# Operand and weight layout in SBUF, the issue order of the split-precision matmuls, and removal of the unused paired-half path

A Trainium2 kernel in Tile, reviewed for correctness before it was run.

## The reference

~~~python
import math
import jax, jax.numpy as jnp
from jax import lax
import numpy as np
D_MODEL = 2048
BATCH = 1
SEQ = 256
DEPTH = 2
N_A = DEPTH // 2
N_B = DEPTH - N_A
N_META = 16
CONV_WIDTH = 3
HEAD_DIM = 128
N_HEADS = D_MODEL // HEAD_DIM
D_FF = ((8 * D_MODEL // 3 + 255) // 256) * 256
BLOCK = 128
PAD = BLOCK - N_META
EPS = 1e-6
NEG = -1e30
kernel_name = "yoco_shortconv_forgetting_attn_meta"
def rms_norm(x, g):
    xf = x.astype(jnp.float32)
    y = xf * lax.rsqrt(jnp.mean(xf * xf, axis=-1, keepdims=True) + EPS)
    return (y * g.astype(jnp.float32)).astype(x.dtype)
def short_conv_mixer(xn, w_in, conv_w, w_out):
    L = xn.shape[1]
    b_gate, c_gate, h = jnp.split(xn @ w_in, 3, axis=-1)
    u = jnp.pad(c_gate * h, ((0, 0), (CONV_WIDTH - 1, 0), (0, 0)))
    conv = sum(u[:, j:j + L, :] * conv_w[j] for j in range(CONV_WIDTH))
    return (b_gate * conv) @ w_out
def swiglu(xn, w_gu, w_down):
    g, u = jnp.split(xn @ w_gu, 2, axis=-1)
    return (jax.nn.silu(g) * u) @ w_down
def shared_kv(h, kv_norm, w_kv, k_norm, w_f, b_f):
    Bsz, L, _ = h.shape
    xn = rms_norm(h, kv_norm)
    k, v = jnp.split(xn @ w_kv, 2, axis=-1)
    k = rms_norm(k.reshape(Bsz, L, N_HEADS, HEAD_DIM), k_norm)
    v = v.reshape(Bsz, L, N_HEADS, HEAD_DIM)
    log_f = jax.nn.log_sigmoid((xn @ w_f + b_f).astype(jnp.float32))
    pad4 = ((0, 0), (PAD, 0), (0, 0), (0, 0))
    k = jnp.pad(k, pad4)
    v = jnp.pad(v, pad4)
    c = jnp.cumsum(jnp.pad(log_f, ((0, 0), (PAD, 0), (0, 0))), axis=1)
    return k, v, jnp.transpose(c, (0, 2, 1))
def forgetting_attention(xn, w_q, q_norm, w_o, k, v, c):
    Bsz, L, _ = xn.shape
    Lp = k.shape[1]
    q = rms_norm((xn @ w_q).reshape(Bsz, L, N_HEADS, HEAD_DIM), q_norm)
    q = jnp.pad(q, ((0, 0), (PAD, 0), (0, 0), (0, 0)))
    scale = 1.0 / math.sqrt(HEAD_DIM)
    kpos = jnp.arange(Lp)
    def block(i):
        start = i * BLOCK
        qb = lax.dynamic_slice_in_dim(q, start, BLOCK, axis=1)
        cq = lax.dynamic_slice_in_dim(c, start, BLOCK, axis=2)
        s = jnp.einsum('bqhd,bkhd->bhqk', qb, k).astype(jnp.float32) * scale
        s = s + (cq[..., :, None] - c[..., None, :])
        qpos = start + jnp.arange(BLOCK)
        mask = (kpos[None, :] <= qpos[:, None]) & (kpos[None, :] >= PAD)
        s = jnp.where(mask, s, NEG)
        p = jax.nn.softmax(s, axis=-1).astype(v.dtype)
        return jnp.einsum('bhqk,bkhd->bqhd', p, v)
    o = lax.map(block, jnp.arange(Lp // BLOCK))
    o = jnp.transpose(o, (1, 0, 2, 3, 4)).reshape(Bsz, Lp, N_HEADS * HEAD_DIM)[:, PAD:]
    return o @ w_o
def setup_inputs(seed: int = 0) -> dict:
    key = jax.random.key(seed)
    ks = jax.random.split(key, 24)
    D, F, H, Dh = D_MODEL, D_FF, N_HEADS, HEAD_DIM
    nrm = lambda k, shape, s: jax.random.normal(k, shape, jnp.float32) * s
    gain = lambda k, shape: 1.0 + nrm(k, shape, 0.02)
    out_s = 0.5 / math.sqrt(DEPTH)
    return {
        "x": nrm(ks[0], (BATCH, SEQ, D), 1.0),
        "meta": nrm(ks[1], (N_META, D), 1.0),
        "a_norm": gain(ks[2], (N_A, D)),
        "a_w_in": nrm(ks[3], (N_A, D, 3 * D), D ** -0.5),
        "a_conv": nrm(ks[4], (N_A, CONV_WIDTH, D), CONV_WIDTH ** -0.5),
        "a_w_out": nrm(ks[5], (N_A, D, D), D ** -0.5 * out_s),
        "kv_norm": gain(ks[6], (D,)),
        "w_kv": nrm(ks[7], (D, 2 * H * Dh), D ** -0.5),
        "k_norm": gain(ks[8], (Dh,)),
        "w_f": nrm(ks[9], (D, H), D ** -0.5),
        "b_f": 3.0 + nrm(ks[10], (H,), 0.5),
        "b_norm": gain(ks[11], (N_B, D)),
        "b_w_q": nrm(ks[12], (N_B, D, H * Dh), D ** -0.5),
        "b_q_norm": gain(ks[13], (N_B, Dh)),
        "b_w_o": nrm(ks[14], (N_B, H * Dh, D), D ** -0.5 * out_s),
        "ffn_norm": gain(ks[15], (DEPTH, D)),
        "ffn_w_gu": nrm(ks[16], (DEPTH, D, 2 * F), D ** -0.5),
        "ffn_w_down": nrm(ks[17], (DEPTH, F, D), F ** -0.5 * out_s),
    }
def reference(x, meta, a_norm, a_w_in, a_conv, a_w_out, kv_norm, w_kv, k_norm, w_f, b_f,
              b_norm, b_w_q, b_q_norm, b_w_o, ffn_norm, ffn_w_gu, ffn_w_down):
    Bsz = x.shape[0]
    meta_b = jnp.broadcast_to(meta.astype(x.dtype)[None], (Bsz, N_META, D_MODEL))
    h = jnp.concatenate([meta_b, x], axis=1)
    k = v = c = None
    for layer in range(DEPTH):
        if layer < N_A:
            h = h + short_conv_mixer(rms_norm(h, a_norm[layer]), a_w_in[layer],
                                     a_conv[layer], a_w_out[layer])
        else:
            if layer == N_A:
                k, v, c = shared_kv(h, kv_norm, w_kv, k_norm, w_f, b_f)
            j = layer - N_A
            h = h + forgetting_attention(rms_norm(h, b_norm[j]), b_w_q[j], b_q_norm[j],
                                         b_w_o[j], k, v, c)
        h = h + swiglu(rms_norm(h, ffn_norm[layer]), ffn_w_gu[layer], ffn_w_down[layer])
    return h[:, N_META:, :]
_drawn_inputs = setup_inputs
def setup_inputs(seed=0):
    import zlib
    import numpy as np
    out = dict(_drawn_inputs(seed))
    spreads = {}
    factors = {'a_norm': 4.59,
     'kv_norm': 47.873,
     'k_norm': 53.11,
     'w_f': 3.758,
     'b_norm': 59.705,
     'b_q_norm': 56.218,
     'ffn_norm': 26.143,
     'b_f': 28.552}
    for name, (base, spread) in spreads.items():
        noise = np.random.default_rng([zlib.crc32(name.encode()), seed]).standard_normal(out[name].shape)
        drawn = base * np.exp(spread * noise) if base else spread * noise
        out[name] = __import__('jax').numpy.asarray(drawn.astype(out[name].dtype))
    for name, factor in factors.items():
        out[name] = (out[name] * factor).astype(out[name].dtype)
    return out
~~~

## The kernel before

This version passed the check below.

~~~python
import math
from contextlib import ExitStack
import concourse.bass as bass
import concourse.tile as tile
from concourse import mybir
from concourse.masks import make_identity
from concourse._compat import with_exitstack
F32 = mybir.dt.float32
F32R = mybir.dt.float32r
I32 = mybir.dt.int32
AF = mybir.ActivationFunctionType
ALU = mybir.AluOpType
P = 128
NM = 16
S = 256
T = NM + S
D = 2048
KT = D // P
F = 5632
FT = F // P
H = 16
EPS = 1e-6
NEG = -1e30
SCALE = 1.0 / math.sqrt(128.0)
ALL = slice(0, T)
REAL = slice(NM, T)
RAW_BUFS = 4
SPLIT_BUFS = 4
XROW = 640
XLO = 320
WPAD, XPAD, BPAD = 40, 48, 8
@with_exitstack
def kernel_body(ctx, tc, x, meta, a_norm, a_w_in, a_conv, a_w_out, kv_norm, w_kv,
                     k_norm, w_f, b_f, b_norm, b_w_q, b_q_norm, b_w_o, ffn_norm,
                     ffn_w_gu, ffn_w_down, out):
    nc = tc.nc
    V, A, G, PE = nc.vector, nc.scalar, nc.gpsimd, nc.tensor
    const = ctx.enter_context(tc.tile_pool(name="const", bufs=1))
    wpool = ctx.enter_context(tc.tile_pool(name="wpool", bufs=1))
    xpool = ctx.enter_context(tc.tile_pool(name="xpool", bufs=1))
    work = ctx.enter_context(tc.tile_pool(name="work", bufs=1))
    wpool.tile([P, WPAD], F32, name="wpad")
    xpool.tile([P, XPAD], F32R, name="xpad")
    psum = ctx.enter_context(tc.tile_pool(name="psum", bufs=8, space=bass.MemoryType.PSUM))
    dram = ctx.enter_context(tc.tile_pool(name="dram", bufs=1, space=bass.MemoryType.DRAM))
    uid, late, pp, bpool = [0], [], [], []
    LATE = {"khi", "klo", "vhi", "vlo", "qhi", "qlo", "pst", "vst", "v3", "c3", "bias", "ck", "sqh", "sql"}
    def nm(s):
        uid[0] += 1
        return f"{s}_{uid[0]}"
    def wt(tag, shape, dt=F32, bufs=1):
        pool = late[0] if tag in LATE else work
        return pool.tile(shape, dt, tag=tag, name=nm(tag), bufs=bufs)
    def ps(tag):
        return psum.tile([P, 512], F32, tag="ps", name=nm(tag), bufs=8)
    panels, slabs, hooks = [], [], {}
    def add_panel(src, cut, mms, posts):
        j = len(panels)
        panels.append((src, cut))
        for s in range(2):
            slabs.append({"panel": j, "half": s, "mm": mms[s], "post": list(posts[s])})
        return len(slabs) - 2
    raw_t, split_t = {}, {}
    def load(i):
        if i >= len(slabs):
            return
        src, cut = panels[slabs[i]["panel"]]
        s = slabs[i]["half"]
        raw_t[i] = wpool.tile([P, 4, 256], F32, tag="raw", name=nm("raw"), bufs=RAW_BUFS)
        nc.sync.dma_start(raw_t[i], src[:, 4 * s:4 * s + 4, :] if cut == "a"
                          else src[:, :, 256 * s:256 * s + 256])
    def split(i):
        if i >= len(slabs):
            return
        part = raw_t.pop(i)
        hi = wpool.tile([P, 4, 256], F32R, tag="whi", name=nm("whi"), bufs=SPLIT_BUFS)
        lo = wpool.tile([P, 4, 256], F32R, tag="wlo", name=nm("wlo"), bufs=SPLIT_BUFS)
        A.activation(hi, part, AF.Copy)
        V.tensor_tensor(out=lo, in0=part, in1=hi.bitcast(F32), op=ALU.subtract)
        split_t[i] = (hi, lo)
        load(i + RAW_BUFS)
    def mm3(acc, whi, wlo, xhi, xlo, first, last):
        PE.matmul(acc, whi, xhi, start=first, stop=False)
        PE.matmul(acc, whi, xlo, start=False, stop=False)
        PE.matmul(acc, wlo, xhi, start=False, stop=last)
    def product(acc, cols, whi, wlo, x, first, last):
        xhi, xlo, both = x
        if both is None:
            mm3(acc[:, cols], whi, wlo, xhi, xlo, first, last)
        else:
            if first:
                PE.matmul(acc, whi, both, start=True, stop=False)
            PE.matmul(acc[:, S:2 * S], wlo, xhi, start=False, stop=False)
            if not first:
                PE.matmul(acc, whi, both, start=False, stop=last)
    def add_up4(w, col, xs, cols, post, delay=0):
        accs = {}
        for pnl in range(4):
            src = w[pnl * 512:(pnl + 1) * 512, col:col + 512].rearrange("(k p) c -> p k c", p=P)
            def mk(s, pnl=pnl):
                def mm(hi, lo):
                    xl = xs()
                    for m in range(2):
                        if pnl == 0:
                            accs[2 * s + m] = ps("acc")
                        for k in range(4):
                            product(accs[2 * s + m], cols, hi[:, k, m * P:(m + 1) * P],
                                    lo[:, k, m * P:(m + 1) * P], xl[4 * pnl + k],
                                    pnl == 0 and k == 0, pnl == 3 and k == 3)
                return mm
            i = add_panel(src, "b", [mk(0), mk(1)], [[], []])
        for s in range(2):
            done = lambda s=s: [post(m, accs[m]) for m in (2 * s, 2 * s + 1)]
            if delay:
                hook(i + s + delay, done)
            else:
                slabs[i + s]["post"].append(done)
    def add_up(w, col, xs, cols, post, delay=0):
        accs = []
        first = None
        for pnl in range(2):
            src = w[pnl * 1024:(pnl + 1) * 1024, col:col + 256].rearrange("(k p) c -> p k c", p=P)
            def mk(s, pnl=pnl):
                def mm(hi, lo):
                    k0 = pnl * 8 + s * 4
                    if k0 == 0:
                        accs.extend([ps("acc"), ps("acc")])
                    xl = xs()
                    for m in range(2):
                        for k in range(4):
                            product(accs[m], cols, hi[:, k, m * P:(m + 1) * P],
                                    lo[:, k, m * P:(m + 1) * P], xl[k0 + k],
                                    k0 + k == 0, k0 + k == KT - 1)
                return mm
            posts = [[], []]
            done = [lambda: [post(m, accs[m]) for m in range(2)]]
            if pnl == 1 and not delay:
                posts[1] = done
            i = add_panel(src, "a", [mk(0), mk(1)], posts)
            if pnl == 1 and delay:
                hook(i + 1 + delay, done[0])
            if first is None:
                first = i
        return first
    def add_down(w, row, xs, cols, post, plain=16):
        first = None
        for pnl in range(4):
            src = w[row:row + 512, pnl * 512:(pnl + 1) * 512].rearrange("(k p) c -> p k c", p=P)
            accs = {}
            def mk(s, accs=accs, pnl=pnl):
                def mm(hi, lo):
                    for m in range(2):
                        xl = [x if pnl * 4 + s * 2 + m < plain else x[:2] + (None,) for x in xs()]
                        acc = accs[s, m] = ps("acc")
                        for k in range(4):
                            product(acc, cols, hi[:, k, m * P:(m + 1) * P],
                                    lo[:, k, m * P:(m + 1) * P], xl[k], k == 0, k == 3)
                return mm
            def mkpost(s, accs=accs, pnl=pnl):
                return lambda: [post(pnl * 4 + s * 2 + m, accs[s, m]) for m in range(2)]
            i = add_panel(src, "b", [mk(0), mk(1)], [[mkpost(0)], [mkpost(1)]])
            if first is None:
                first = i
        return first
    def hook(i, fn):
        hooks.setdefault(i, []).append(fn)
    ident = const.tile([P, P], F32, name="ident")
    make_identity(nc, ident)
    onesr = const.tile([P, P], F32R, name="onesr")
    ones = onesr.bitcast(F32)
    G.memset(ones, 1.0)
    epsb = const.tile([P, 1], F32, name="epsb")
    G.memset(epsb, EPS)
    small = const.tile([P, 4], F32, name="small")
    gcol = const.tile([P, P], F32, name="gcol")
    h = [const.tile([P, T], F32, name=f"h{k}") for k in range(KT)]
    AN, KVN, BN, FN, CW = 0, 16, 32, (48, 64), 80
    wps = ps("warm")
    for _ in range(7):
        PE.matmul(wps[:, 0:P], ones, ones, start=True, stop=True)
    warm = const.tile([P, 1], F32, name="warm")
    A.activation(warm, ones[:, 0:1], AF.Copy)
    state = {}
    def halves(n):
        return False
    def make_operand(key, src, gain, cols):
        k = len(state[key])
        n = cols.stop - cols.start
        both = xpool.tile([P, XROW], F32R, tag=f"x{k}", name=nm(f"x{k}"))
        at = S if halves(n) else XLO
        hi, lo = both[:, 0:n], both[:, at:at + n]
        A.activation(hi, src, AF.Copy, scale=gain)
        V.scalar_tensor_tensor(out=lo, in0=src, scalar=gain, in1=hi.bitcast(F32),
                               op0=ALU.mult, op1=ALU.subtract)
        state[key].append((hi, lo, both[:, 0:2 * n] if halves(n) else None))
    def add_square(k, src, cols, pool=False):
        if k == 0:
            state["sq"] = wt("sqacc", [P, T])
            A.activation(state["sq"][:, cols], src, AF.Square)
        else:
            t = wt("sq", [P, T], bufs=3)
            if pool:
                G.tensor_tensor(out=t[:, cols], in0=src, in1=src, op=ALU.mult)
            else:
                A.activation(t[:, cols], src, AF.Square)
            G.tensor_tensor(out=state["sq"][:, cols], in0=state["sq"][:, cols],
                            in1=t[:, cols], op=ALU.add)
    def rsqrt_dve(out, m, y2):
        V.tensor_scalar(out=out.bitcast(I32), in0=m.bitcast(I32), scalar1=-0.5,
                        scalar2=float(0x5F3759DF), op0=ALU.mult, op1=ALU.add)
        for _ in range(3):
            V.tensor_tensor(out=y2, in0=out, in1=out, op=ALU.mult)
            V.scalar_tensor_tensor(out=y2, in0=y2, scalar=-0.5, in1=m,
                                   op0=ALU.mult, op1=ALU.mult)
            V.scalar_tensor_tensor(out=out, in0=y2, scalar=1.5, in1=out,
                                   op0=ALU.add, op1=ALU.mult)
    def norm_stats(key, cols):
        acc = ps("aux")
        PE.matmul(acc[:, cols], ones, state["sq"][:, cols], start=True, stop=True)
        m, y2 = wt("tmpa", [P, T], bufs=2), wt("tmpb", [P, T], bufs=2)
        r = wt("rstd", [P, T])
        V.tensor_scalar(out=m[:, cols], in0=acc[:, cols], scalar1=1.0 / D, scalar2=EPS,
                        op0=ALU.mult, op1=ALU.add)
        rsqrt_dve(r[:, cols], m[:, cols], y2[:, cols])
        state[key] = r
    def new_hidden():
        return xpool.tile([P, 4, XROW], F32R, tag="hid", name=nm("hid"), bufs=2)
    def hidden_parts(hid, k, n):
        at = S if halves(n) else XLO
        return hid[:, k, 0:n], hid[:, k, at:at + n]
    def put_hidden(hid, k, src, n):
        hi, lo = hidden_parts(hid, k, n)
        A.activation(hi, src, AF.Copy)
        V.tensor_tensor(out=lo, in0=src, in1=hi.bitcast(F32), op=ALU.subtract)
    def hidden_view(hid, n, both=False):
        return [hidden_parts(hid, k, n) + (hid[:, k, 0:2 * n] if both else None,) for k in range(4)]
    def half_sum(acc):
        t = wt("u", [P, T + 2], bufs=3)[:, 0:S]
        A.activation(t, acc[:, S:2 * S], AF.Copy)
        V.tensor_tensor(out=t, in0=acc[:, 0:S], in1=t, op=ALU.add)
        return t
    def add_residual_halves(m, acc, late):
        if late:
            for c in range(2):
                V.tensor_tensor(out=h[m][:, REAL], in0=h[m][:, REAL],
                                in1=acc[:, c * S:(c + 1) * S], op=ALU.add)
        else:
            t = wt("u", [P, T + 2], bufs=3)[:, 0:S]
            A.activation(t, acc[:, S:2 * S], AF.Copy)
            V.tensor_tensor(out=h[m][:, REAL], in0=h[m][:, REAL], in1=acc[:, 0:S], op=ALU.add)
            G.tensor_tensor(out=h[m][:, REAL], in0=h[m][:, REAL], in1=t, op=ALU.add)
    def add_residual(m, acc, cols):
        V.tensor_tensor(out=h[m][:, cols], in0=h[m][:, cols], in1=acc[:, cols], op=ALU.add)
    start = tc.tile_pool(name="start", bufs=1)
    spool = start.__enter__()
    x0 = [spool.tile([P, 2, 512], F32, name=f"x0_{c}") for c in range(4)]
    m0 = spool.tile([NM, D], F32, name="m0")
    growa = spool.tile([16, P], F32, name="growa")
    grow = spool.tile([112, P], F32, name="grow")
    def start_loads():
        def xload(c):
            nc.sync.dma_start(x0[c], x[0, :, c * 512:(c + 1) * 512].rearrange("(b p) c -> p b c", p=P))
        xload(0)
        nc.sync.dma_start(growa, a_norm.rearrange("o (k p) -> (o k) p", p=P))
        nc.sync.dma_start(m0, meta)
        load(0)
        load(1)
        xload(1)
        load(2)
        load(3)
        xload(2)
        xload(3)
        G.dma_start(grow[0:16, :], kv_norm.rearrange("(k p) -> k p", p=P))
        G.dma_start(grow[16:32, :], b_norm.rearrange("o (k p) -> (o k) p", p=P))
        G.dma_start(grow[32:64, :], ffn_norm.rearrange("l (k p) -> (l k) p", p=P))
        G.dma_start(grow[64:112, :], a_conv.rearrange("o j (k p) -> (o j k) p", p=P))
        gp = ps("aux")
        PE.transpose(out=gp[:, 0:16], in_=growa, identity=ident[:16, :16])
        V.tensor_copy(gcol[:, 0:16], gp[:, 0:16])
        state["xa"] = []
    def start_group(c):
        for k in range(4 * c, 4 * c + 4):
            tp = ps("aux")
            o = (k % 4) * P
            PE.transpose(out=tp[:, 0:NM], in_=m0[:, k * P:(k + 1) * P], identity=ident[:NM, :NM])
            for b in range(2):
                PE.transpose(out=tp[:, NM + b * P:NM + (b + 1) * P], in_=x0[c][:, b, o:o + P],
                             identity=ident)
            make_operand("xa", tp[:, ALL], gcol[:, AN + k:AN + k + 1], ALL)
            (V.tensor_copy if k % 2 else A.copy)(h[k], tp[:, ALL])
    def start_gains():
        gp = ps("aux")
        PE.transpose(out=gp[:, 0:112], in_=grow, identity=ident[:112, :112])
        V.tensor_copy(gcol[:, 16:128], gp[:, 0:112])
    def start_squares(ks):
        for k in ks:
            add_square(k, h[k], ALL, pool=k % 4 == 3)
    def start_done():
        start.__exit__(None, None, None)
        bpool.append(ctx.enter_context(tc.tile_pool(name="bpool", bufs=1)))
        bpool[0].tile([P, BPAD], F32R, name="bpad")
        late.append(ctx.enter_context(tc.tile_pool(name="late", bufs=1)))
        pp.extend(late[0].tile([P, 512], F32R, name=t) for t in ("phi", "plo"))
        for t in pp:
            G.memset(t[:, 0:P].bitcast(F32), 0.0)
        G.dma_start(small[:, 0:1], k_norm.rearrange("(p o) -> p o", o=1))
        G.dma_start(small[:, 1:2], b_q_norm.rearrange("o p -> p o"))
        G.dma_start(small[0:H, 2:3], b_f.rearrange("(p o) -> p o", o=1))
        state["wf"] = wt("ck", [P, T])[:, 0:KT * H].rearrange("p (k c) -> p k c", k=KT)
        G.dma_start(state["wf"], w_f.rearrange("(k p) c -> p k c", p=P))
    a_in, a_out = a_w_in[0], a_w_out[0]
    def conv_phase():
        nch = 4
        hid = {}
        for c in range(nch):
            col, uu = c * 512, {}
            def post_c(m, acc, uu=uu):
                cs = wt(("cs", "sc")[m // 2], [P, T], bufs=2)
                V.tensor_tensor(out=cs, in0=acc[:, ALL], in1=state["ra"], op=ALU.mult)
                uu["c", m] = cs
            def post_h(m, acc, uu=uu, c=c):
                hs = wt("tmpa", [P, T], bufs=2)
                V.tensor_tensor(out=hs, in0=acc[:, ALL], in1=state["ra"], op=ALU.mult)
                u = wt("u", [P, T + 2], bufs=3)
                G.memset(u[:, 0:2], 0.0)
                G.tensor_tensor(out=u[:, 2:], in0=uu["c", m], in1=hs, op=ALU.mult)
                w = [gcol[:, CW + 16 * j + 4 * c + m:CW + 16 * j + 4 * c + m + 1] for j in range(3)]
                t = wt(("cv", "bias")[m // 2], [P, T], bufs=2)
                A.activation(t, u[:, 0:T], AF.Copy, scale=w[0])
                for j in (1, 2):
                    V.scalar_tensor_tensor(out=t, in0=u[:, j:j + T], scalar=w[j], in1=t,
                                           op0=ALU.mult, op1=ALU.add)
                G.tensor_tensor(out=t, in0=t, in1=state["ra"], op=ALU.mult)
                uu["v", m] = t
            def post_b(m, acc, uu=uu, c=c):
                if m == 0:
                    hid[c] = new_hidden()
                z = wt("tmpb", [P, T], bufs=2)
                V.tensor_tensor(out=z, in0=acc[:, ALL], in1=uu["v", m], op=ALU.mult)
                put_hidden(hid[c], m, z, T)
            xs = lambda: state["xa"]
            add_up4(a_in, D + col, xs, ALL, post_c, 0 if c else 2)
            if c == 0:
                hook(6, lambda: norm_stats("ra", ALL))
            add_up4(a_in, 2 * D + col, xs, ALL, post_h)
            add_up4(a_in, col, xs, ALL, post_b)
            for cc in ([c - 1] if 0 < c < nch - 1 else [c - 1, c] if c else []):
                def post_o(m, acc, cc=cc):
                    add_residual(m, acc, ALL)
                    if cc == nch - 1:
                        after_residual(m, "xf0", FN[0], ALL)
                add_down(a_out, cc * 512, lambda cc=cc: hidden_view(hid[cc], T), ALL, post_o)
    def after_residual(m, key, g, cols):
        if m == 0:
            state[key] = []
        make_operand(key, h[m][:, cols], gcol[:, g + m:g + m + 1], cols)
        add_square(m, h[m][:, cols], cols)
    def make_xb(m):
        if m == 0:
            state["xb"] = []
        hi, lo = (bpool[0].tile([P, S], F32R, tag=f"b{c}{m}", name=nm(f"b{c}{m}")) for c in "hl")
        t = wt("bias", [P, P + NM + T], bufs=2)[:, 0:S]
        gain = gcol[:, BN + m:BN + m + 1]
        A.activation(t, h[m][:, REAL], AF.Copy, scale=gain)
        A.activation(hi, t, AF.Copy)
        G.tensor_tensor(out=lo, in0=t, in1=hi.bitcast(F32), op=ALU.subtract)
        state["xb"].append((hi, lo, None))
    def ffn_phase(layer, cols, after):
        gu, dn = ffn_w_gu[layer], ffn_w_down[layer]
        nch = FT // 4
        n = cols.stop - cols.start
        pair = halves(n)
        plain = 14
        hid = {}
        xkey, rkey = f"xf{layer}", f"rf{layer}"
        for c in range(nch):
            col, uu = c * 512, {}
            def post_g(m, acc, uu=uu):
                r = state[rkey][:, cols]
                g = half_sum(acc) if pair else acc[:, cols]
                gs = wt("tmpa", [P, T], bufs=2)[:, 0:n]
                V.tensor_tensor(out=gs, in0=g, in1=r, op=ALU.mult)
                th = wt("tmpb", [P, T], bufs=2)[:, 0:n]
                A.activation(th, gs, AF.Tanh, scale=0.5)
                a = wt(("cs", "sc")[m // 2], [P, T], bufs=2)[:, 0:n]
                V.scalar_tensor_tensor(out=a, in0=th, scalar=1.0, in1=gs,
                                       op0=ALU.add, op1=ALU.mult)
                G.tensor_tensor(out=a, in0=a, in1=r, op=ALU.mult)
                uu[m] = a
            def post_u(m, acc, uu=uu, c=c):
                if m == 0:
                    hid[c] = new_hidden()
                u = half_sum(acc) if pair else acc[:, cols]
                z = wt("cv", [P, T], bufs=2)[:, 0:n]
                V.scalar_tensor_tensor(out=z, in0=uu[m], scalar=0.5, in1=u,
                                       op0=ALU.mult, op1=ALU.mult)
                put_hidden(hid[c], m, z, n)
            xs = lambda: state[xkey]
            if c == 0:
                hook(len(slabs) + 2, lambda: norm_stats(rkey, cols))
            add_up4(gu, col, xs, cols, post_g)
            add_up4(gu, F + col, xs, cols, post_u)
            for cc in ([c - 1] if 0 < c < nch - 1 else [c - 1, c] if c else []):
                def post_o(m, acc, cc=cc):
                    if pair and (cc < nch - 1 or m < plain):
                        add_residual_halves(m, acc, cc == nch - 1 and m >= plain - 2)
                    else:
                        add_residual(m, acc, cols)
                    if cc == nch - 1:
                        after(m)
                i = add_down(dn, cc * 512, lambda cc=cc: hidden_view(hid[cc], n, pair), cols,
                             post_o, plain if cc == nch - 1 else 16)
        return i
    cdram = dram.tile([H, T], F32, name="cdram")
    cq = const.tile([P, 2, H], F32, name="cq")
    def gate_mm():
        wfr = state["wf"]
        wfh, wfl = (wt(t, [P, T], F32R, bufs=2)[:, 0:KT * H].rearrange("p (k c) -> p k c", k=KT)
                    for t in ("sqh", "sql"))
        A.activation(wfh, wfr, AF.Copy)
        V.tensor_tensor(out=wfl, in0=wfr, in1=wfh.bitcast(F32), op=ALU.subtract)
        acc = ps("aux")
        for k in range(KT):
            xhi, xlo, _ = state["xkv"][k]
            mm3(acc[:H, ALL], wfh[:, k, :], wfl[:, k, :], xhi, xlo, k == 0, k == KT - 1)
        f = wt("tmpa", [P, T], bufs=2)
        V.tensor_tensor(out=f[:H], in0=acc[:H, ALL], in1=state["rkv"][:H], op=ALU.mult)
        V.tensor_scalar(out=f[:H], in0=f[:H], scalar1=small[:H, 2:3], scalar2=None, op0=ALU.add)
        e = wt("tmpb", [P, T], bufs=2)
        A.activation(e[:H], f[:H], AF.Abs)
        A.activation(e[:H], e[:H], AF.Exp, scale=-1.0)
        A.activation(e[:H], e[:H], AF.Ln, bias=1.0)
        lf = wt("cs", [P, T], bufs=2)
        V.scalar_tensor_tensor(out=lf[:H], in0=f[:H], scalar=0.0, in1=e[:H],
                               op0=ALU.min, op1=ALU.subtract)
        one = wt("cv", [P, T], bufs=2)
        G.memset(one[:H], 1.0)
        c = wt("sqacc", [P, T])
        V.tensor_tensor_scan(out=c[:H], data0=one[:H], data1=lf[:H], initial=0.0,
                             op0=ALU.mult, op1=ALU.add)
        state["cT"] = c
        nc.gpsimd.dma_start(cdram, c[:H])
    def gate_tr():
        acc = ps("aux")
        for b in range(2):
            PE.transpose(out=acc[:, b * H:(b + 1) * H],
                         in_=state["cT"][:H, NM + b * P:NM + (b + 1) * P], identity=ident[:H, :H])
        V.tensor_copy(cq.rearrange("p b h -> p (b h)"), acc[:, 0:2 * H])
    heads = {}
    QW = (slice(0, P + NM), slice(P + NM, P + NM + T))
    def head_square(d, name, raw, n):
        sq = wt("sq", [P, T], bufs=3)[:, 0:n]
        A.activation(sq, raw, AF.Square)
        hi = wt("sqh", [P, T], F32R, bufs=2)[:, 0:n]
        lo = wt("sql", [P, T], F32R, bufs=2)[:, 0:n]
        A.activation(hi, sq, AF.Copy)
        G.tensor_tensor(out=lo, in0=sq, in1=hi.bitcast(F32), op=ALU.subtract)
        d[name] = (raw, hi, lo)
    def head_norm(d, name, gain, n, tag):
        raw, sh, sl = d[name]
        acc = ps("aux")
        PE.matmul(acc[:, 0:n], onesr, sh, start=True, stop=False)
        PE.matmul(acc[:, 0:n], onesr, sl, start=False, stop=True)
        y = wt("tmpb", [P, T], bufs=2)[:, 0:n]
        t = wt("cs", [P, T], bufs=2)[:, 0:n]
        A.activation(t, acc[:, 0:n], AF.Ln, scale=1.0 / P, bias=epsb)
        A.activation(y, t, AF.Exp, scale=-0.5)
        V.scalar_tensor_tensor(out=t, in0=acc[:, 0:n], scalar=EPS * P, in1=y,
                               op0=ALU.add, op1=ALU.mult)
        V.scalar_tensor_tensor(out=t, in0=t, scalar=-0.5 / P, in1=y, op0=ALU.mult, op1=ALU.mult)
        V.scalar_tensor_tensor(out=y, in0=t, scalar=1.5, in1=y, op0=ALU.add, op1=ALU.mult)
        kn = wt("cv", [P, T], bufs=2)[:, 0:n]
        A.activation(kn, raw, AF.Copy, scale=gain)
        G.tensor_tensor(out=kn, in0=kn, in1=y, op=ALU.mult)
        hi = wt(f"{tag}hi", [P, n], F32R, bufs=2)
        lo = wt(f"{tag}lo", [P, n], F32R, bufs=2)
        A.activation(hi, kn, AF.Copy)
        G.tensor_tensor(out=lo, in0=kn, in1=hi.bitcast(F32), op=ALU.subtract)
        d[tag] = (hi, lo)
    def k_post(hd, acc):
        d = heads.setdefault(hd, {})
        kr = wt("u", [P, T + 2], bufs=3)[:, 0:T]
        V.tensor_tensor(out=kr, in0=acc[:, ALL], in1=state["rkv"], op=ALU.mult)
        head_square(d, "ksq", kr, T)
    def k_norm_stage(hd):
        head_norm(heads[hd], "ksq", small[:, 0:1], T, "k")
    def v_post(hd, acc):
        vs = wt("u", [P, T + 2], bufs=3)[:, 0:T]
        V.tensor_tensor(out=vs, in0=acc[:, ALL], in1=state["rkv"], op=ALU.mult)
        heads[hd]["vs"] = vs
    KA, KC, KB = slice(0, P), slice(P, P + NM), slice(P + NM, T)
    def stack3(dst, src, order):
        hi, again, lo = (dst[..., c:c + NM] for c in order)
        V.tensor_copy(hi, src)
        V.tensor_copy(again, hi.bitcast(F32))
        V.tensor_tensor(out=lo, in0=src, in1=hi.bitcast(F32), op=ALU.subtract)
    def v_stage(hd):
        vs = heads[hd]["vs"]
        v3 = wt("v3", [P, 3 * NM], F32R, bufs=2)
        stack3(v3, vs[:, KC], (0, NM, 2 * NM))
        acc = ps("aux")
        PE.transpose(out=acc[:, 0:P], in_=vs[:, KA], identity=ident)
        PE.transpose(out=acc[:, P:2 * P], in_=vs[:, KB], identity=ident)
        PE.transpose(out=acc[:3 * NM, 2 * P:3 * P], in_=v3.bitcast(F32), identity=ident)
        hi = wt("vhi", [P, 2, P], F32R, bufs=2)
        lo = wt("vlo", [P, 2, P], F32R, bufs=2)
        st = wt("vst", [3 * NM, P], F32R, bufs=2)
        src = acc[:, 0:2 * P].rearrange("p (a b) -> p a b", b=P)
        A.activation(hi, src, AF.Copy)
        V.tensor_tensor(out=lo, in0=src, in1=hi.bitcast(F32), op=ALU.subtract)
        A.activation(st, acc[:3 * NM, 2 * P:3 * P], AF.Copy)
        heads[hd]["v"] = (hi, lo, st)
    def q_post(hd, acc):
        qr = wt("u", [P, T + 2], bufs=3)[:, 0:S]
        V.tensor_tensor(out=qr, in0=acc[:, REAL], in1=state["rkv"][:, REAL], op=ALU.mult)
        head_square(heads[hd], "qsq", qr, S)
    def q_norm_stage(hd):
        head_norm(heads[hd], "qsq", small[:, 1:2], S, "q")
    def bias_stage(hd):
        ck = wt("ck", [P, T])
        nc.gpsimd.dma_start(ck, cdram[hd].partition_broadcast(P))
        bias = wt("bias", [P, QW[1].stop], bufs=2)
        for b in range(2):
            o = bias[:, QW[b]]
            n = QW[b].stop - QW[b].start
            G.tensor_scalar(out=o, in0=ck[:, 0:n], scalar1=-1.0, scalar2=cq[:, b, hd:hd + 1],
                            op0=ALU.mult, op1=ALU.add)
            G.affine_select(out=o, in_=o, pattern=[[-1, n]], compare_op=ALU.is_ge,
                            fill=NEG, base=NM + b * P, channel_multiplier=1)
        heads[hd]["bias"] = bias
    def scores(hd):
        d = heads[hd]
        (qh, ql), (kh, kl) = d["q"], d["k"]
        s = wt("sc", [P, QW[1].stop], bufs=2)
        for b in range(2):
            c = slice(b * P, (b + 1) * P)
            n = (S, T)[b]
            acc = ps("aux")
            mm3(acc[:, 0:n], qh[:, c], ql[:, c], kh[:, 0:n], kl[:, 0:n], True, True)
            o = s[:, QW[b]]
            V.scalar_tensor_tensor(out=o, in0=acc[:, 0:QW[b].stop - QW[b].start], scalar=SCALE,
                                   in1=d["bias"][:, QW[b]], op0=ALU.mult, op1=ALU.add)
            st = wt("sst", [P, 4], bufs=4)
            V.reduce_max(out=st[:, 0:1], in_=o, axis=mybir.AxisListType.X)
            V.tensor_scalar(out=st[:, 1:2], in0=st[:, 0:1], scalar1=-1.0, scalar2=None, op0=ALU.mult)
            A.activation(o, o, AF.Exp, bias=st[:, 1:2], accum_out=st[:, 2:3])
            V.reciprocal(st[:, 3:4], st[:, 2:3])
            A.activation(o, o, AF.Copy, scale=st[:, 3:4])
        c3 = wt("c3", [P, 2, 3 * NM], F32R, bufs=2)
        stack3(c3, s[:, P:].rearrange("p (b c) -> p b c", b=2)[:, :, 0:NM], (0, 2 * NM, NM))
        d["p"] = (s, c3)
    def p_trans(hd):
        d = heads[hd]
        s, c3 = d["p"]
        phi, plo = pp
        a1, a2 = ps("aux"), ps("aux")
        w = QW[1].start
        for j, c in enumerate((w + P + NM, 0, w)):
            PE.transpose(out=a1[:, j * P:(j + 1) * P], in_=s[:, c:c + P], identity=ident)
        for b in range(2):
            PE.transpose(out=a2[:3 * NM, b * P:(b + 1) * P], in_=c3[:, b].bitcast(F32), identity=ident)
        A.activation(phi[:, P:], a1[:, 0:3 * P], AF.Copy)
        V.tensor_tensor(out=plo[:, P:], in0=a1[:, 0:3 * P], in1=phi[:, P:].bitcast(F32),
                        op=ALU.subtract)
        pst = wt("pst", [3 * NM, S], F32R)
        A.activation(pst, a2[:3 * NM, 0:S], AF.Copy)
        d["pst"] = pst
    ohid = {}
    def pv(hd):
        d = heads[hd]
        vh, vl, vst = d["v"]
        phi, plo = pp
        acc = ps("aux")
        o = acc[:, 0:S]
        mm3(o, vh[:, 0], vl[:, 0], phi[:, S:], plo[:, S:], True, False)
        mm3(o, vh[:, 1], vl[:, 1], phi[:, 0:S], plo[:, 0:S], False, False)
        PE.matmul(o, vst, d["pst"], start=False, stop=True)
        if hd % 4 == 0:
            ohid[hd // 4] = new_hidden()
        put_hidden(ohid[hd // 4], hd % 4, o, S)
    def attn_phase():
        wq, wo = b_w_q[0], b_w_o[0]
        def attn_hooks(i, g, d=0):
            a, b = 2 * g, 2 * g + 1
            hook(i + d + 1, lambda: scores(a))
            hook(i + d + 1, lambda: v_stage(a))
            hook(i + d + 2, lambda: scores(b))
            hook(i + d + 2, lambda: v_stage(b))
            hook(i + d + 4, lambda: p_trans(a))
            hook(i + d + 6, lambda: pv(a))
            hook(i + d + 6, lambda: p_trans(b))
            hook(i + d + (7 if g == 7 else 8), lambda: pv(b))
        def add_wo(c):
            def post_o(m, acc):
                add_residual(m, acc, REAL)
                if c == 3:
                    after_residual(m, "xf1", FN[1], REAL)
            return add_down(wo, c * 512, lambda: hidden_view(ohid[c], S), REAL, post_o)
        xkv, xb = (lambda: state["xkv"]), (lambda: state["xb"])
        for g in range(8):
            def add_q():
                return add_up(wq, g * 256, xb, REAL, lambda m, acc, g=g: q_post(2 * g + m, acc))
            if g == 0:
                hook(len(slabs) + 2, lambda: norm_stats("rkv", ALL))
            i = add_up(w_kv, g * 256, xkv, ALL, lambda m, acc, g=g: k_post(2 * g + m, acc),
                       0 if g else 1)
            e = 0 if g else 3
            if g > 0:
                attn_hooks(i, g - 1, 3 if g == 1 else 0)
                j = add_q()
            add_up(w_kv, D + g * 256, xkv, ALL, lambda m, acc, g=g: v_post(2 * g + m, acc))
            if g == 0:
                j = add_q()
                for q in range(8):
                    hook(i + 3 + q // 2 * 2, lambda q=q: [make_xb(2 * q), make_xb(2 * q + 1)])
                hook(i + 5, lambda: tc.keep_in_program_order(
                    A.preload_act_table_set("natural_log_exp_and_others")))
                hook(i + 9, gate_mm)
                hook(i + 13, gate_tr)
            hook(i + e + 5, lambda g=g: k_norm_stage(2 * g))
            hook(i + e + 6, lambda g=g: k_norm_stage(2 * g + 1))
            hook(j + 5, lambda g=g: q_norm_stage(2 * g))
            hook(j + 6, lambda g=g: q_norm_stage(2 * g + 1))
            hook(i + (11 if g else 13), lambda g=g: bias_stage(2 * g))
            hook(i + (12 if g else 14), lambda g=g: bias_stage(2 * g + 1))
            if g in (2, 4):
                add_wo(g // 2 - 1)
        i = add_wo(2)
        attn_hooks(i, 7)
        add_wo(3)
    fin = {}
    def final_post(m):
        fin[m] = True
    def final_tr(mts):
        n = len(mts) * P
        o = wpool.tile([P, 4, 256], F32, tag="raw", name=nm("raw"), bufs=RAW_BUFS)
        o = o.rearrange("p a b -> p (a b)")[:, 0:2 * n].rearrange("p (b c) -> p b c", b=2)
        for b in range(2):
            acc = ps("aux")
            for j, m in enumerate(mts):
                PE.transpose(out=acc[:, j * P:(j + 1) * P],
                             in_=h[m][:, NM + b * P:NM + (b + 1) * P], identity=ident)
            (A.copy if b else V.tensor_copy)(o[:, b], acc[:, :n])
        c = mts[0] * P
        nc.sync.dma_start(out[0, :, c:c + n].rearrange("(b p) c -> p b c", p=P), o)
    conv_phase()
    ffn_phase(0, ALL, lambda m: after_residual(m, "xkv", KVN, ALL))
    attn_phase()
    i = ffn_phase(1, REAL, final_post)
    for q in range(8):
        hook(min(i + q + 1, i + 7), lambda q=q: final_tr([2 * q, 2 * q + 1]))
    start_loads()
    start_group(0)
    split(0)
    split(1)
    split(2)
    extra = {0: [lambda: start_group(1)],
             1: [lambda: start_group(2)],
             2: [lambda: start_squares(range(0, 8))],
             3: [lambda: start_group(3)],
             4: [lambda: start_squares(range(8, 16)), start_gains],
             5: [start_done]}
    look = SPLIT_BUFS - 1
    for i in range(len(slabs)):
        slabs[i]["mm"](*split_t.pop(i))
        for fn in extra.get(i, []):
            fn()
        split(i + look)
        for fn in slabs[i]["post"] + hooks.get(i, []):
            fn()
_INS = ["x", "meta", "a_norm", "a_w_in", "a_conv", "a_w_out", "kv_norm", "w_kv", "k_norm",
        "w_f", "b_f", "b_norm", "b_w_q", "b_q_norm", "b_w_o", "ffn_norm", "ffn_w_gu", "ffn_w_down"]
_OUTS = [((1, S, D), "float32")]
def kernel(**inputs):
    import numpy as _np
    import concourse.bacc as _bacc
    import concourse.tile as _tile
    from concourse import mybir as _mybir
    from concourse.bass_utils import run_bass_kernel_spmd as _run
    nc = _bacc.Bacc("TRN2", target_bir_lowering=False, num_devices=1)
    arrays, args = {}, []
    for name in _INS:
        a = _np.ascontiguousarray(inputs[name])
        arrays[f"in_{name}_dram"] = a
        args.append(nc.dram_tensor(f"in_{name}_dram", a.shape, _mybir.dt.from_np(a.dtype),
                                   kind="ExternalInput").ap())
    for i, (shape, dtype) in enumerate(_OUTS):
        dt = _mybir.dt.from_np(_np.dtype(dtype))
        args.append(nc.dram_tensor(f"out_{i}_dram", shape, dt, kind="ExternalOutput").ap())
    with _tile.TileContext(nc, schedule_with_timeline_sim=True) as tc:
        kernel_body(tc, *args)
    r = _run(nc, [arrays], core_ids=[0])
    return r.results[0]["out_0_dram"]
~~~

## The change

The change sets where the hi and lo parts of activations and weights start in SBUF. Activation rows shrink to 592 elements, their 256-column operands get an offset that depends on `k`, and weight rows used with 272-column operands are spaced 272 apart. It moves the four-tile K loop into `product`, which for full-width work issues all hi·hi terms, then hi·lo, then lo·hi. It also drops the `halves`/`both` path, which was permanently off, so each operand becomes a plain `(hi, lo)` pair.

~~~diff
--- before.py
+++ after.py
@@ -25,11 +25,15 @@
 ALL = slice(0, T)
 REAL = slice(NM, T)
 RAW_BUFS = 4
 SPLIT_BUFS = 4
-XROW = 640
+XROW = 592
 XLO = 320
-WPAD, XPAD, BPAD = 40, 48, 8
+WROW = 272
+WPAD, XPAD, BPAD = 40, 64, 56
+def row(k, n):
+    at = 0 if n == T else (48 - 16 * k) % 64
+    return at, at + (XLO if n == T else S)
 @with_exitstack
 def kernel_body(ctx, tc, x, meta, a_norm, a_w_in, a_conv, a_w_out, kv_norm, w_kv,
                      k_norm, w_f, b_f, b_norm, b_w_q, b_q_norm, b_w_o, ffn_norm,
                      ffn_w_gu, ffn_w_down, out):
@@ -53,13 +57,13 @@
         return pool.tile(shape, dt, tag=tag, name=nm(tag), bufs=bufs)
     def ps(tag):
         return psum.tile([P, 512], F32, tag="ps", name=nm(tag), bufs=8)
     panels, slabs, hooks = [], [], {}
-    def add_panel(src, cut, mms, posts):
+    def add_panel(src, cut, mms, posts, cols):
         j = len(panels)
         panels.append((src, cut))
         for s in range(2):
-            slabs.append({"panel": j, "half": s, "mm": mms[s], "post": list(posts[s])})
+            slabs.append({"panel": j, "half": s, "wide": cols == ALL, "mm": mms[s], "post": list(posts[s])})
         return len(slabs) - 2
     raw_t, split_t = {}, {}
     def load(i):
         if i >= len(slabs):
@@ -72,28 +76,29 @@
     def split(i):
         if i >= len(slabs):
             return
         part = raw_t.pop(i)
-        hi = wpool.tile([P, 4, 256], F32R, tag="whi", name=nm("whi"), bufs=SPLIT_BUFS)
-        lo = wpool.tile([P, 4, 256], F32R, tag="wlo", name=nm("wlo"), bufs=SPLIT_BUFS)
+        n = WROW if slabs[i]["wide"] else 256
+        hi, lo = (wpool.tile([P, 4 * WROW], F32R, tag=t, name=nm(t), bufs=SPLIT_BUFS)[:, 0:4 * n]
+                  .rearrange("p (k c) -> p k c", c=n)[:, :, 0:256] for t in ("whi", "wlo"))
         A.activation(hi, part, AF.Copy)
         V.tensor_tensor(out=lo, in0=part, in1=hi.bitcast(F32), op=ALU.subtract)
         split_t[i] = (hi, lo)
         load(i + RAW_BUFS)
     def mm3(acc, whi, wlo, xhi, xlo, first, last):
         PE.matmul(acc, whi, xhi, start=first, stop=False)
         PE.matmul(acc, whi, xlo, start=False, stop=False)
         PE.matmul(acc, wlo, xhi, start=False, stop=last)
-    def product(acc, cols, whi, wlo, x, first, last):
-        xhi, xlo, both = x
-        if both is None:
-            mm3(acc[:, cols], whi, wlo, xhi, xlo, first, last)
+    def product(acc, cols, hi, lo, m, xl, first, last):
+        c = slice(m * P, (m + 1) * P)
+        if cols == ALL:
+            order = [(hi, 0, k) for k in range(4)] + [(hi, 1, k) for k in range(4)]
+            order += [(lo, 0, k) for k in range(4)]
         else:
-            if first:
-                PE.matmul(acc, whi, both, start=True, stop=False)
-            PE.matmul(acc[:, S:2 * S], wlo, xhi, start=False, stop=False)
-            if not first:
-                PE.matmul(acc, whi, both, start=False, stop=last)
+            order = [(w, part, k) for k in range(4) for w, part in ((hi, 0), (hi, 1), (lo, 0))]
+        for j, (w, part, k) in enumerate(order):
+            PE.matmul(acc[:, cols], w[:, k, c], xl[k][part], start=first and j == 0,
+                      stop=last and j == 11)
     def add_up4(w, col, xs, cols, post, delay=0):
         accs = {}
         for pnl in range(4):
             src = w[pnl * 512:(pnl + 1) * 512, col:col + 512].rearrange("(k p) c -> p k c", p=P)
@@ -102,14 +107,12 @@
                     xl = xs()
                     for m in range(2):
                         if pnl == 0:
                             accs[2 * s + m] = ps("acc")
-                        for k in range(4):
-                            product(accs[2 * s + m], cols, hi[:, k, m * P:(m + 1) * P],
-                                    lo[:, k, m * P:(m + 1) * P], xl[4 * pnl + k],
-                                    pnl == 0 and k == 0, pnl == 3 and k == 3)
+                        product(accs[2 * s + m], cols, hi, lo, m, xl[4 * pnl:4 * pnl + 4],
+                                pnl == 0, pnl == 3)
                 return mm
-            i = add_panel(src, "b", [mk(0), mk(1)], [[], []])
+            i = add_panel(src, "b", [mk(0), mk(1)], [[], []], cols)
         for s in range(2):
             done = lambda s=s: [post(m, accs[m]) for m in (2 * s, 2 * s + 1)]
             if delay:
                 hook(i + s + delay, done)
@@ -126,40 +129,34 @@
                     if k0 == 0:
                         accs.extend([ps("acc"), ps("acc")])
                     xl = xs()
                     for m in range(2):
-                        for k in range(4):
-                            product(accs[m], cols, hi[:, k, m * P:(m + 1) * P],
-                                    lo[:, k, m * P:(m + 1) * P], xl[k0 + k],
-                                    k0 + k == 0, k0 + k == KT - 1)
+                        product(accs[m], cols, hi, lo, m, xl[k0:k0 + 4], k0 == 0, k0 == KT - 4)
                 return mm
             posts = [[], []]
             done = [lambda: [post(m, accs[m]) for m in range(2)]]
             if pnl == 1 and not delay:
                 posts[1] = done
-            i = add_panel(src, "a", [mk(0), mk(1)], posts)
+            i = add_panel(src, "a", [mk(0), mk(1)], posts, cols)
             if pnl == 1 and delay:
                 hook(i + 1 + delay, done[0])
             if first is None:
                 first = i
         return first
-    def add_down(w, row, xs, cols, post, plain=16):
+    def add_down(w, row, xs, cols, post):
         first = None
         for pnl in range(4):
             src = w[row:row + 512, pnl * 512:(pnl + 1) * 512].rearrange("(k p) c -> p k c", p=P)
             accs = {}
             def mk(s, accs=accs, pnl=pnl):
                 def mm(hi, lo):
                     for m in range(2):
-                        xl = [x if pnl * 4 + s * 2 + m < plain else x[:2] + (None,) for x in xs()]
                         acc = accs[s, m] = ps("acc")
-                        for k in range(4):
-                            product(acc, cols, hi[:, k, m * P:(m + 1) * P],
-                                    lo[:, k, m * P:(m + 1) * P], xl[k], k == 0, k == 3)
+                        product(acc, cols, hi, lo, m, xs(), True, True)
                 return mm
             def mkpost(s, accs=accs, pnl=pnl):
                 return lambda: [post(pnl * 4 + s * 2 + m, accs[s, m]) for m in range(2)]
-            i = add_panel(src, "b", [mk(0), mk(1)], [[mkpost(0)], [mkpost(1)]])
+            i = add_panel(src, "b", [mk(0), mk(1)], [[mkpost(0)], [mkpost(1)]], cols)
             if first is None:
                 first = i
         return first
     def hook(i, fn):
@@ -180,20 +177,18 @@
         PE.matmul(wps[:, 0:P], ones, ones, start=True, stop=True)
     warm = const.tile([P, 1], F32, name="warm")
     A.activation(warm, ones[:, 0:1], AF.Copy)
     state = {}
-    def halves(n):
-        return False
     def make_operand(key, src, gain, cols):
         k = len(state[key])
         n = cols.stop - cols.start
-        both = xpool.tile([P, XROW], F32R, tag=f"x{k}", name=nm(f"x{k}"))
-        at = S if halves(n) else XLO
-        hi, lo = both[:, 0:n], both[:, at:at + n]
+        t = xpool.tile([P, XROW], F32R, tag=f"x{k}", name=nm(f"x{k}"))
+        a, b = row(k, n)
+        hi, lo = t[:, a:a + n], t[:, b:b + n]
         A.activation(hi, src, AF.Copy, scale=gain)
         V.scalar_tensor_tensor(out=lo, in0=src, scalar=gain, in1=hi.bitcast(F32),
                                op0=ALU.mult, op1=ALU.subtract)
-        state[key].append((hi, lo, both[:, 0:2 * n] if halves(n) else None))
+        state[key].append((hi, lo))
     def add_square(k, src, cols, pool=False):
         if k == 0:
             state["sq"] = wt("sqacc", [P, T])
             A.activation(state["sq"][:, cols], src, AF.Square)
@@ -225,31 +220,16 @@
         state[key] = r
     def new_hidden():
         return xpool.tile([P, 4, XROW], F32R, tag="hid", name=nm("hid"), bufs=2)
     def hidden_parts(hid, k, n):
-        at = S if halves(n) else XLO
-        return hid[:, k, 0:n], hid[:, k, at:at + n]
+        a, b = row(k, n)
+        return hid[:, k, a:a + n], hid[:, k, b:b + n]
     def put_hidden(hid, k, src, n):
         hi, lo = hidden_parts(hid, k, n)
         A.activation(hi, src, AF.Copy)
         V.tensor_tensor(out=lo, in0=src, in1=hi.bitcast(F32), op=ALU.subtract)
-    def hidden_view(hid, n, both=False):
-        return [hidden_parts(hid, k, n) + (hid[:, k, 0:2 * n] if both else None,) for k in range(4)]
-    def half_sum(acc):
-        t = wt("u", [P, T + 2], bufs=3)[:, 0:S]
-        A.activation(t, acc[:, S:2 * S], AF.Copy)
-        V.tensor_tensor(out=t, in0=acc[:, 0:S], in1=t, op=ALU.add)
-        return t
-    def add_residual_halves(m, acc, late):
-        if late:
-            for c in range(2):
-                V.tensor_tensor(out=h[m][:, REAL], in0=h[m][:, REAL],
-                                in1=acc[:, c * S:(c + 1) * S], op=ALU.add)
-        else:
-            t = wt("u", [P, T + 2], bufs=3)[:, 0:S]
-            A.activation(t, acc[:, S:2 * S], AF.Copy)
-            V.tensor_tensor(out=h[m][:, REAL], in0=h[m][:, REAL], in1=acc[:, 0:S], op=ALU.add)
-            G.tensor_tensor(out=h[m][:, REAL], in0=h[m][:, REAL], in1=t, op=ALU.add)
+    def hidden_view(hid, n):
+        return [hidden_parts(hid, k, n) for k in range(4)]
     def add_residual(m, acc, cols):
         V.tensor_tensor(out=h[m][:, cols], in0=h[m][:, cols], in1=acc[:, cols], op=ALU.add)
     start = tc.tile_pool(name="start", bufs=1)
     spool = start.__enter__()
@@ -363,22 +343,20 @@
         gain = gcol[:, BN + m:BN + m + 1]
         A.activation(t, h[m][:, REAL], AF.Copy, scale=gain)
         A.activation(hi, t, AF.Copy)
         G.tensor_tensor(out=lo, in0=t, in1=hi.bitcast(F32), op=ALU.subtract)
-        state["xb"].append((hi, lo, None))
+        state["xb"].append((hi, lo))
     def ffn_phase(layer, cols, after):
         gu, dn = ffn_w_gu[layer], ffn_w_down[layer]
         nch = FT // 4
         n = cols.stop - cols.start
-        pair = halves(n)
-        plain = 14
         hid = {}
         xkey, rkey = f"xf{layer}", f"rf{layer}"
         for c in range(nch):
             col, uu = c * 512, {}
             def post_g(m, acc, uu=uu):
                 r = state[rkey][:, cols]
-                g = half_sum(acc) if pair else acc[:, cols]
+                g = acc[:, cols]
                 gs = wt("tmpa", [P, T], bufs=2)[:, 0:n]
                 V.tensor_tensor(out=gs, in0=g, in1=r, op=ALU.mult)
                 th = wt("tmpb", [P, T], bufs=2)[:, 0:n]
                 A.activation(th, gs, AF.Tanh, scale=0.5)
@@ -389,9 +367,9 @@
                 uu[m] = a
             def post_u(m, acc, uu=uu, c=c):
                 if m == 0:
                     hid[c] = new_hidden()
-                u = half_sum(acc) if pair else acc[:, cols]
+                u = acc[:, cols]
                 z = wt("cv", [P, T], bufs=2)[:, 0:n]
                 V.scalar_tensor_tensor(out=z, in0=uu[m], scalar=0.5, in1=u,
                                        op0=ALU.mult, op1=ALU.mult)
                 put_hidden(hid[c], m, z, n)
@@ -401,16 +379,12 @@
             add_up4(gu, col, xs, cols, post_g)
             add_up4(gu, F + col, xs, cols, post_u)
             for cc in ([c - 1] if 0 < c < nch - 1 else [c - 1, c] if c else []):
                 def post_o(m, acc, cc=cc):
-                    if pair and (cc < nch - 1 or m < plain):
-                        add_residual_halves(m, acc, cc == nch - 1 and m >= plain - 2)
-                    else:
-                        add_residual(m, acc, cols)
+                    add_residual(m, acc, cols)
                     if cc == nch - 1:
                         after(m)
-                i = add_down(dn, cc * 512, lambda cc=cc: hidden_view(hid[cc], n, pair), cols,
-                             post_o, plain if cc == nch - 1 else 16)
+                i = add_down(dn, cc * 512, lambda cc=cc: hidden_view(hid[cc], n), cols, post_o)
         return i
     cdram = dram.tile([H, T], F32, name="cdram")
     cq = const.tile([P, 2, H], F32, name="cq")
     def gate_mm():
@@ -420,9 +394,9 @@
         A.activation(wfh, wfr, AF.Copy)
         V.tensor_tensor(out=wfl, in0=wfr, in1=wfh.bitcast(F32), op=ALU.subtract)
         acc = ps("aux")
         for k in range(KT):
-            xhi, xlo, _ = state["xkv"][k]
+            xhi, xlo = state["xkv"][k]
             mm3(acc[:H, ALL], wfh[:, k, :], wfl[:, k, :], xhi, xlo, k == 0, k == KT - 1)
         f = wt("tmpa", [P, T], bufs=2)
         V.tensor_tensor(out=f[:H], in0=acc[:H, ALL], in1=state["rkv"][:H], op=ALU.mult)
         V.tensor_scalar(out=f[:H], in0=f[:H], scalar1=small[:H, 2:3], scalar2=None, op0=ALU.add)
~~~

## The check

The check is the build for the chip, then a run in the instruction-level simulator with its race detector on. The run must end, and the outputs must be finite and agree with the reference within bounds. The ways it can end:

A. it passes
B. a data race: two accesses to the same memory (SBUF, PSUM or DRAM) that nothing orders, a PSUM bank conflict among them
C. a semaphore race: a wait that different increments can meet, or an increment or clear that is not ordered with a wait and can change what the wait sees
D. deadlock or hang: instructions wait on each other for ever, whether the build finds the cycle, the simulator stops, or the run times out
E. NaN or inf turns up in an output or on the way
F. wrong values: finite, but they differ from the reference by more than the check allows
G. a read of memory that was never written or still holds another tile's data, or an access out of bounds
H. the build refuses the kernel: no space, an operand or instruction that the hardware rules do not allow, or a check of the builder such as low-precision accumulation
I. the chip stops the program with an error

## The review, before the run

**Activation row bounds.** `row(k, n)` gives (0, 320) for n = 272, so lo ends at 320 + 272 = 592, exactly `XROW`. For n = 256 the start is `(48 - 16 * k) % 64`, one of 48, 32, 16 or 0. At worst hi is 48:304 and lo is 304:560. Hi and lo never overlap, and no row of `hid` spills into the next. Writers and readers share the same slices: `make_operand` stores the pair it wrote, and `put_hidden` and `hidden_view` both go through `hidden_parts`. The n values agree too: conv uses T on both sides, FFN uses its own `n`, and `pv` writes S where `add_wo` reads S.

**Name shadowing.** `add_down(w, row, ...)` has a parameter named like the new function. It only slices `w` with it. `hidden_parts` and `make_operand` resolve `row` at module level, since `kernel_body` binds no such name.

**Weight tiles.** Each is 4·272 = 1088 elements. The view is `[:, 0:4 * n]`, rearranged with `c=n`, then `[:, :, 0:256]`. Both n = 272 and n = 256 give [128, 4, 256], matching `part`. The 16-element gaps are never written, but `w[:, k, c]` reads only columns 0:256. Bitcasting a strided 3-D view already occurs in `stack3`. Each `split` makes new tiles, so a change of pitch in a slot waits for the earlier tile's readers.

**The `wide` flag.** `cols == ALL` compares slices by value, and all three builders pass `cols` to `add_panel`. The flag affects only pitch, so even a wrong flag would not change values.

**Accumulation groups.** Both orders contain 12 matmuls, with the same three products for each of four k. `start=first and j == 0` fires once per group:
- `add_up4`: `first` at panel 0, `last` at panel 3.
- `add_up`: `k0 == 0` and `k0 == KT - 4`, which is 12.
- `add_down`: one call with both true.

Each accumulator is a `[P, 512]` fp32 tile, which is a whole bank. The Trainium skill's PSUM page says a starting matmul clears written-bits over its bank and written quadrants; no second open group shares that bank. The first matmul covers all of `cols`, so later ones add to fresh data.

**Operand indices.** `xl[4 * pnl:4 * pnl + 4]` and `xl[k0:k0 + 4]` select the same K tiles as before, and `product` indexes them 0..3. For `add_up`, the "a" cut loads rows `4s:4s+4`, which matches `k0 = pnl * 8 + s * 4`.

**Tuple arity.** `make_xb`, `make_operand` and `hidden_view` now make pairs. `gate_mm` unpacks two. No use of `both`, `halves`, `plain` or `half_sum` remains.

**Slots and order.** `ps("acc")` is still requested and first written in the same order as before. `x{k}` tiles are replaced only in posts that follow every matmul on the earlier key; `hid` keeps two buffers. No hook index moved, because the slab count is unchanged.

**Space, per partition.** Weight tiles add 8 · 256 = 2048 B. The 16 x tiles save 3072 B and the two hidden tiles save 1536 B. The pads add 64 + 192 = 256 B. The net is 2304 B less. Rounding the 2368 B x tiles up to 2432 B would still leave a saving.

**Alignment.** All new offsets are multiples of 16 elements, far above the element-size rule on the skill's SBUF page. Every compute operand still starts at partition 0.

**Numerics.** Full-width sums in `product` are regrouped inside each block of four k. The terms are identical, and only fp32 rounding order moves.

The place that deserves the least trust is the strided `whi`/`wlo` view, since it is the one new access shape on two engines. The shape and bounds arithmetic above closes it.

Chances: A 94%, B 1%, C 0.5%, D 1%, E 0.5%, F 1%, G 0.5%, H 1.3%, I 0.2%.

Forecast: A

## The result

The version passed the check. It also gave the right result on a Trainium2 chip.

## Why

The change moves data inside tiles and reorders matmuls inside one accumulation group. It adds no buffer, DMA or cross-engine hand-off, so Tile still derives the ordering from the same tile reads and writes.

**Activation rows.** `row(k, n)` gives lo the range 320:592 when n is 272, which ends exactly at `XROW = 592`. When n is 256, the start is 48, 32, 16 or 0, and hi and lo lie back to back. The furthest end is 560. Python's `%` returns a non-negative value for a positive divisor, so `(48 - 16 * k) % 64` is also safe for k from 4 to 15. A fixed `XLO` added to the shifted start would have reached 48 + 320 + 256 = 624, past `XROW`. Starting lo at 256 for the 272-wide case would have overwritten the end of hi.

**Writer and reader agreement.** `make_operand` appends the very slices it wrote. `put_hidden` and `hidden_view` both call `hidden_parts`, with the same k and the same n in each phase. Had only one of them taken the shifted start, matmuls would have read unwritten columns or mixed hi with lo.

**Weight views.** `[:, 0:4 * n]`, then `c=n`, then `[:, :, 0:256]` gives [128, 4, 256] at either pitch. `A.activation(hi, part, AF.Copy)` and the subtraction fill it completely. The 16 columns between rows at pitch 272 stay unwritten, but `c = slice(m * P, (m + 1) * P)` ends at 256 at most. Reading a full 272-column row would have touched memory the simulator fills with NaN.

**Accumulation flags.** Each call to `product` issues 12 matmuls. `start=first and j == 0` is true on only the first matmul of a group. Writing `start=first` alone would have cleared the written-bits on each of the 12 matmuls, and the partial sum would have been overwritten. The chip does not guard these flags, so wrong numbers would be the only sign there.

The boundaries moved from single K tiles to blocks of four. In `add_up`, `k0` takes 0, 4, 8 and 12, so the end test had to become `k0 == KT - 4`. The old value `KT - 1` is never reached, so no matmul would have been marked as last. What the check would make of that was not run.

**Order of terms.** For full-width work in `product` the hi·hi, hi·lo and lo·hi terms are grouped over four k. The narrower work keeps the old order for each k. Every product appears once in both, so only fp32 rounding can differ. `ps` tiles hold 512 fp32 values, a full bank, so no other open group can clear an accumulator's bits.

**Removed path.** `halves` always returned False, so `both` was always None in `product` and the branches that needed a paired operand never executed. The tuples shrink to pairs at all three makers, and `gate_mm` was changed to unpack two. Leaving `xhi, xlo, _` there would have stopped the build with a Python error.

**Space.** The weight tiles add 2048 B per partition and the pads 256 B. The operand tiles and hidden tiles give back 3072 B and 1536 B. The total falls by 2304 B before rounding.

The pass does not show whether the new offsets or the new order make the kernel faster. It also gives no error margin, so how far the regrouped sums moved the result is unknown.

## On a chip

The skill's PSUM page says that PSUM state from an earlier kernel persists within a process; here every group opens with a starting matmul, and the result on the Trainium2 chip was right. Whether the new layout and order change the run time on the chip rests on nothing shown.

## The review in hindsight

The forecast was right. The deciding steps were the bounds of `row` ("exactly `XROW`"), the check that writers and readers share slices, and the count of 12 matmuls with one `start` per group. The check that `first` and `last` match the new blocks of four settled a place where arguments kept their names while their meaning changed.

One step was thinner than the rest. "Only fp32 rounding order moves" is correct, but it does not say how much rounding the check could tolerate. The reference scales `k_norm` by 53.11 and `b_q_norm` by 56.218, so attention scores have a spread of roughly 3000, and small relative errors in k become larger absolute errors in the softmax input. The review could have added that the q projection uses `REAL` and so keeps its old order, leaving only the full-width products regrouped. The pass shows that the difference was tolerable, though not by what margin.

## What to carry to other kernels

When operands move inside a tile, work out the last column for every width and every index, and confirm that writer and reader take their slices from one function. When a loop moves into a helper, recount which call and which iteration set `start` and `stop`, because conditions on single steps must become conditions on blocks. When a branch is deleted as dead, find the line that kept it off, then check every place that unpacks the values it carried.
